# A change to a kernel

A Trainium2 kernel in raw Bass. Each change is traced through the code before it is run; then its result is given, and at the end why.

## The inputs

From the reference program:

~~~python
D_MODEL = 1024
BATCH = 1
SEQ = 128
DEPTH = 2
DEC_BATCH = 1
DEC_SEQ = 512
PAST_LEN = 128
GRID_W = 64
HEAD_DIM = 64
A_HEADS = 8
A_KV_HEADS = 2
B_HEADS = 8
NA_ROWS = 8
NA_COLS = 16
Q_BLOCK = 128
ROPE_THETA = 10000.0
D_INNER = 2 * D_MODEL
SSD_HEAD_DIM = 64
SSD_HEADS = D_INNER // SSD_HEAD_DIM
SSD_GROUPS = 4
SSD_STATE = 128
SSD_CONV = 5
SSD_CHUNK = 128
D_FF = 2816
N_MOD = 9
N_ATTN_LAYERS = (DEPTH + 1) // 2
N_SSD_LAYERS = DEPTH // 2
EPS = 1e-6
A_Q = A_HEADS * HEAD_DIM
A_KV = A_KV_HEADS * HEAD_DIM
B_W = B_HEADS * HEAD_DIM
ATTN_IN = A_Q + 2 * A_KV + 3 * B_W
ATTN_OUT = A_Q + B_W
SSD_BC = SSD_GROUPS * SSD_STATE
SSD_CONV_DIM = D_INNER + 2 * SSD_BC
SSD_IN = D_INNER + SSD_CONV_DIM + 2 * SSD_HEADS
kernel_name = "hybrid_flow_gqa_natten_ssd_macaron"
~~~

The reference program's inputs, by name, type and shape:

~~~text
x_prompt: float32 [1, 128, 1024]
x_sample: float32 [1, 512, 1024]
cache_attn_k: float32 [1, 1, 128, 2, 64]
cache_attn_v: float32 [1, 1, 128, 2, 64]
cache_na_k: float32 [1, 1, 128, 8, 64]
cache_na_v: float32 [1, 1, 128, 8, 64]
state_ssd_fwd: float32 [1, 1, 32, 64, 128]
state_ssd_bwd: float32 [1, 1, 32, 64, 128]
c: float32 [1, 1024]
c_ctx: float32 [1024]
w_mod: float32 [2, 1024, 9216]
b_mod: float32 [2, 9216]
norm_pre: float32 [2, 3, 1024]
norm_post: float32 [2, 3, 1024]
ffn_w_gate: float32 [2, 2, 1024, 2816]
ffn_w_up: float32 [2, 2, 1024, 2816]
ffn_w_down: float32 [2, 2, 2816, 1024]
attn_w_in: float32 [1, 1024, 2304]
attn_w_out: float32 [1, 1024, 1024]
attn_q_norm: float32 [1, 64]
attn_k_norm: float32 [1, 64]
na_rpb: float32 [1, 8, 15, 31]
ssd_w_in: float32 [1, 1024, 5184]
ssd_conv_w: float32 [1, 5, 3072]
ssd_conv_b: float32 [1, 3072]
ssd_dt_bias: float32 [1, 64]
ssd_a_log: float32 [1, 2, 32]
ssd_d: float32 [1, 32]
ssd_norm: float32 [1, 2048]
ssd_w_out: float32 [1, 2048, 1024]
~~~

## The kernel

This version passes the check below. Parts that the changes do not touch are left out, as marked.

~~~python
import concourse.bass as bass
from concourse import mybir
from contextlib import ExitStack
import numpy as np
F32 = mybir.dt.float32
F32R = mybir.dt.float32r
ACT = mybir.ActivationFunctionType
ALU = mybir.AluOpType
AXX = mybir.AxisListType.X
D = 1024
KD = D // 128
CTX, LAT = 128, 512
T = CTX + LAT
# ... lines 14 to 22 left out
HD = 64
BLK = T // 128
ZT, XT, BCT = 16, 16, 8
# ... lines 26 to 39 left out
def phases_of(s):
# ... lines 41 to 48 left out
    return [Phase("sz", s, AHEAD, KD, "F", "sz", freer="act"), Phase("sdt", s, 1, KD, "M", "sdt"),
            Phase("szB", s, ZT - AHEAD, KD, "M", "sz", AHEAD, freer="act"), Phase("sx", s, XT + BCT, KD, "M", "sx"),
            Phase("soutA", s, KD, KD, "M", "soutA"),
            Phase("soutB", s, KD, KD, "L", "soutB")]
def units_of(phases):
    units = []
    for p in phases:
# ... lines 56 to 63 left out
        else:
            order = [*range(XT, p.N), *range(XT)] if p.name == "sx" else range(p.N)
# ... lines 66 to 75 left out
        u.before = [tenant[b] for b in u.banks if b in tenant]
# ... lines 77 to 99 left out
GROUPS, GH = 4, 8
LATE = (4, 3, 2)
PREPASS = [(j, g) for g in range(GROUPS) for j in LATE]
ITEMS = [(j, g) for j in range(BLK) for g in range(GROUPS)]
STATES = [(j, g, 1) for j, g in PREPASS] + [(j, g, w) for j, g in ITEMS for w in ((0, 1) if j == 0 else (0,) if j < BLK - 1 else ())]
# ... lines 105 to 123 left out
        job.before = []
# ... lines 125 to 130 left out
def build(nc, d, subs):
# ... lines 132 to 147 left out
    with ctx:
# ... lines 149 to 190 left out
        vt = at("vt", [128, BLK, 128], 55296)
# ... lines 192 to 206 left out
        xs = at("xs", [128, XT + BCT, T], 0)
# ... lines 208 to 212 left out
        dtt = at("dtt", [128, BLK, 64], 83968)
        da = at("da", [128, BLK, 64], 85248)
        wdt = at("wdt", [128, 2, BLK, 32], 86528)
        cd = at("cd", [128, BLK, 64], 87808)
        dtr = at("dtr", [128, T], 89088)
        cw = at("cw", [128, 24, 6], 91648)
        svec = at("svec", [128, 2 * XT + 64 + 1], 92224)
        dvec, gvec, arow, dtb = svec[:, 0:XT], svec[:, XT:2 * XT], svec[:, 32:96], svec[:, 96:97]
# ... lines 221 to 226 left out
        ec = at("ec", [128, 2, BLK, 32], 89088)
        lndt = at("lndt", [128, BLK, 64], 90368)
        cols_a = mflat[:, 0:1280].rearrange("p (j r) -> p j r", j=BLK)
        cols_d = nbuf[:, T:3 * T].rearrange("p (j r) -> p j r", j=BLK)
# ... lines 231 to 242 left out
        xtok = nbuf[:, 0:1024].rearrange("p (b c) -> p b c", b=2)
        ssq = nbuf[:, 1024:1024 + T]
        rflat = raw[:, :, :].rearrange("p a b -> p (a b)")
        xw = rflat[:, 0:1024].rearrange("p (b c) -> p b c", b=2)
# ... lines 247 to 252 left out
        P = ctx.enter_context(nc.psum_tensor("P", [128, 8, 512], F32))
# ... lines 254 to 337 left out
        wdt_done = sem("wdt_done")
# ... lines 339 to 344 left out
        x_cp = sem("x_cp")
        b_tr = sem("b_tr")
        b_cp = sem("b_cp")
        cb_done = sem("cb_done")
        xw_done = sem("xw_done")
        s_sum = sem("s_sum")
        s_done = sem("s_done")
# ... lines 352 to 354 left out
        m_done = sem("m_done")
# ... lines 356 to 380 left out
        def chunk(j):
            return slice(128 * j, 128 * j + 128)
# ... lines 383 to 393 left out
        def y_bank(i):
            return 7 if ITEMS[i][0] == BLK - 1 and i % 2 else 6
# ... lines 396 to 434 left out
        def _(sp):
# ... lines 436 to 484 left out
            def ssd_states(p):
# ... lines 486 to 491 left out
                for i, (j, g) in enumerate(ITEMS):
                    if i >= 2:
                        sp.wait_ge(y_done, i - 1)
                    sp.dma_start(zin[:, i % 2, :, :], d["zspill"][4 * g:4 * g + 4][:, :, chunk(j)].rearrange("f p t -> p f t")).then_inc(z_back[i % 2], 16)
                    if 1 <= i <= GROUPS:
                        for w in range(2):
                            k = 2 * (i - 1) + w
                            sp.wait_ge(s_done, len(PREPASS) + k + 1)
                            sp.dma_start(d["s_ctx"][w][:, 512 * (i - 1):512 * i], so[:, k % 4, :]).then_inc(st_out[k % 4], 16)
                sp.wait_ge(y_done, len(ITEMS))
# ... lines 502 to 528 left out
        def _(pool):
            G = nc.gpsimd
            def add_square(kind, s, h, k):
                i = added_before(kind, s) + ADDED[kind].index(k)
# ... lines 533 to 537 left out
            def blocks(j, t):
                n = 2 * j + t
                if n == 0:
                    pool.wait_ge(rows_done, 2)
                    pool.wait_ge(unit_done, by_name["soutA", 4].u0)
                    pool.wait_ge(xs_done, XT + BCT + 2)
                if n >= 2:
                    pool.wait_ge(seg_done, 2 * (GROUPS * (j - 1) + 2 * t + 2))
                G.tensor_tensor(rk[t].rearrange("p (h l) -> p h l", h=GH), bc_mid(rk_rows[:, t, chunk(j)], GH), bc_last(hmask, 128),
# ... lines 547 to 551 left out
            def offs(i):
                pool.wait_ge(offm_done, i - GROUPS + 1)
                G.tensor_tensor(toff[:, i % 2, 0:512], toff[:, i % 2, 0:512], toff[:, i % 2, 512:1024], ALU.add).then_inc(off_sum, 1)
            def squares(i):
                j, g = ITEMS[i]
# ... lines 557 to 559 left out
                if g == 0:
                    G.tensor_tensor(ssq[:, chunk(j)], sq4[:, 0:128], sq4[:, 128:256], ALU.add).then_inc(g_add, 1)
                else:
# ... lines 563 to 565 left out
                    G.tensor_tensor(ssq[:, chunk(j)], ssq[:, chunk(j)], sq4[:, 0:128], ALU.add).then_inc(g_add, 1)
            def scan():
                blocks(0, 0)
                blocks(0, 1)
                for i in range(-1, len(ITEMS)):
                    nxt = i + 1
                    if nxt < len(ITEMS):
                        both(nxt, 0)
                        if ITEMS[nxt][0]:
# ... lines 575 to 578 left out
                    if nxt < len(ITEMS):
                        j, g = ITEMS[nxt]
                        if g % 2 and j + 1 < BLK:
                            blocks(j + 1, g // 2)
                squares(len(ITEMS) - 1)
# ... lines 584 to 607 left out
        def _(act):
# ... lines 609 to 614 left out
            def square(kind, s, h, k):
# ... lines 616 to 621 left out
                elif k - 2 in ADDED[kind]:
                    act.wait_ge(ssq_add[h], added_before(kind, s) + ADDED[kind].index(k - 2) + 1)
                elif k - 2 in DIRECT[kind]:
                    act.wait_ge(sq_sum[h], direct_before(kind, s) + DIRECT[kind].index(k - 2) + 1)
                src = x if kind == PRE else ft
                nc.scalar.square(sq_slot(h, k), half(src[:, k, :], h)).then_inc(sq_done[h], 1)
            def post_factor(s, k):
                act.wait_ge(fac_ready, 2 * s + 2)
                act.wait_ge(sq_done[0], KD * norm_no(POST, s) + k + 1)
                for c, t0, t1 in SIDES[0]:
                    ins = nc.scalar.activation(ft[:, k, t0:t1], ft[:, k, t0:t1], ACT.Identity, scale=gp[:, k, c:c + 1])
                ins.then_inc(fac_done, 1)
            def root(kind, s, h):
# ... lines 635 to 638 left out
                else:
                    act.wait_ge(tot_done[h], n)
                    act.wait_ge(consts, 1)
                    nc.scalar.activation(rb[:, h, :], norm_total(kind, s, h), ACT.Ln, bias=eps[:, 0:1], scale=1.0 / D).then_inc(lg_done[h], 1)
                act.wait_ge(lg_done[h], n)
                nc.scalar.activation(rb[:, h, :], rb[:, h, :], ACT.Exp, scale=-0.5).then_inc(rb_ready[h], 1)
# ... lines 645 to 683 left out
            def head_root(k):
# ... lines 685 to 688 left out
                nc.scalar.activation(two(r), P[:, 6:8, 0:C], ACT.Ln, bias=eps[:, 0:1], scale=1.0 / HD).then_inc(hq_log, 1)
                act.wait_ge(hq_log, k + 1)
                nc.scalar.activation(r, r, ACT.Exp, scale=-0.5).then_inc(hq_root, 1)
# ... lines 692 to 700 left out
            def exps(job):
# ... lines 702 to 704 left out
                for h in range(2):
                    act.wait_ge(nm_done, maxima(job, h))
                    nc.scalar.activation(pb[:, i % 2, h, 0:job.n], score(job)[:, h, :], ACT.Exp, bias=st[:, 1, q, h:h + 1],
                                         scale=1.0 if job.kind[0] == "n" else HD ** -0.5,
                                         accum_out=st[:, 2, q, h:h + 1]).then_inc(p_done, 1)
            def shares(job):
                i, q = job.i, job.i % 4
                act.wait_ge(rc_done, i - 15)
                for h in range(2):
                    p = pb[:, i % 2, h, 0:job.n]
                    nc.scalar.activation(p, p, ACT.Copy, scale=st[:, 3, q, h:h + 1]).then_inc(pn_done, 1)
# ... lines 716 to 736 left out
                for i in range(len(jobs) + 1):
                    if i and jobs[i - 1].kind != "gl":
                        shares(jobs[i - 1])
                    if i < len(jobs):
                        exps(jobs[i])
                        if jobs[i].kind == "nl" and jobs[i].b == 3 and jobs[i].t < 2:
                            load_bias(jobs[i].t + 2)
                    if i:
                        turn(jobs[i - 1])
            def convolved(u):
                q, n = u.u - u.p.u0, u.n
                b = q % 2
                if n == 20:
                    for i in range(4):
                        act.wait_ge(z_out[i], 16 * len(z_units[i::4]))
                act.wait_ge(conv_done, q + 3)
                nc.scalar.activation(xs[:, n, 0:CTX], cv[:, b, 0:CTX], ACT.Silu)
                nc.scalar.activation(xs[:, n, CTX:T], cv[:, b, CTX + 4:T + 4], ACT.Silu).then_inc(xs_done, 1)
            def decays(m):
                A = nc.scalar.activation
                if m == 0:
                    act.wait_ge(sp_dve, 1)
                    A(ex[0:64, :], neg[0:64, :], ACT.Exp).then_inc(sp_act, 1)
                    act.wait_ge(sp_dve, 2)
                    A(sp_ln[0:64, :], up[0:64, :], ACT.Ln).then_inc(sp_act, 1)
                    act.wait_ge(ssd_in, 64)
                    A(arow, arow, ACT.Exp).then_inc(sp_act, 1)
                    nc.scalar.copy(identr, ident)
                    nc.scalar.copy(tmaskr, tmask)
                if m == 2:
                    act.wait_ge(dt_floor, 1)
                    A(lndt[:, :, :], lndt[:, :, :], ACT.Ln).then_inc(ln_done, 1)
                if m == 3:
                    act.wait_ge(dec_sum, 1)
                    A(wdt[:, :, :, :], P[:, 6, 0:320].rearrange("p (w j h) -> p w j h", w=2, j=BLK), ACT.Exp).then_inc(dec_exp, 1)
                    A(cd[:, :, :], P[:, 7, 0:320].rearrange("p (j h) -> p j h", j=BLK), ACT.Exp).then_inc(dec_exp, 1)
                if m == 4:
                    act.wait_ge(dec_sum, 2)
                    A(ec[:, :, :, :], P[:, 6, 0:320].rearrange("p (w j h) -> p w j h", w=2, j=BLK), ACT.Exp).then_inc(dec_exp, 1)
                if m in (5, 6):
                    act.wait_ge(rows_sum, m - 4)
                    if m == 6:
                        act.wait_ge(rows_done, 1)
                    nc.scalar.copy(hi_rows.bitcast(F32R), flat(3)[:, 0:T]).then_inc(rows_hi, 1)
            def scan():
                A = nc.scalar.activation
                act.wait_ge(xs_done, XT + BCT + 2)
                for g in range(GROUPS):
                    act.wait_ge(b_tr, g + 1)
                    if g:
                        act.wait_ge(s_sum, len(LATE) * g)
                    nc.scalar.copy(btok[:, 0:128 * len(LATE)], P[:, 5, 0:128 * len(LATE)]).then_inc(b_cp, 1)
                def tokens_of(j):
                    act.wait_ge(b_tr, GROUPS + j + 1)
                    act.wait_ge(s_sum, sum(1 for x in STATES[len(PREPASS):] if x[0] < j) + len(PREPASS))
                    nc.scalar.copy(btok[:, :], P[:, 7, :]).then_inc(b_cp, 1)
                def exps(i, hf):
                    act.wait_ge(seg_done, 2 * i + hf + 1)
                    if i >= 2:
                        act.wait_ge(diag_done, i - 1)
                    A(em[:, i % 2, 512 * hf:512 * hf + 512], P[:, 0, :], ACT.Exp).then_inc(e_done, 1)
# ... lines 798 to 803 stand in the diff
                    if i:
                        act.wait_ge(g_add, i)
                    nc.scalar.square(sq4[:, :].rearrange("p (q l) -> p q l", q=4), xs[:, 4 * g:4 * g + 4, chunk(j)]).then_inc(g_sq, 1)
                for i in range(-1, len(ITEMS)):
                    nxt = i + 1
                    if nxt < len(ITEMS):
                        act.wait_ge(x_tr, len(PREPASS) + nxt + 1)
                        if nxt >= 2:
                            act.wait_ge(diag_done, nxt - 1)
                            act.wait_ge(xw_done, max(n for n, x in enumerate(STATES) if n >= len(PREPASS) and x[0:2] <= ITEMS[nxt - 2]) + 1)
                        nc.scalar.copy(xtok[:, nxt % 2, :], P[:, 2, :]).then_inc(x_cp, 1)
                        exps(nxt, 0)
# ... lines 816 to 824 stand in the diff
                    nc.scalar.copy((xh if f < KD else yh)[:, f % KD, :], xs[:, f, :]).then_inc(y_high, 1)
                for f in range(KD):
                    high_y(f)
                square_y(len(ITEMS) - 1)
                for f in range(KD, ZT):
                    high_y(f)
            for c in range(2):
                for q in range(2):
                    act.wait_ge(cond_spread, 2 * c + q + 1)
                    nc.scalar.activation(sc[c][:, 512 * q:512 * q + 512], P[:, 2 * c + q, :], ACT.Silu).then_inc(silu_c, 1)
                if c == 0:
                    act.wait_ge(cols_in, 16)
                    nc.scalar.activation(cond_cols[:, :, :], cond_cols[:, :, :], ACT.Silu).then_inc(cols_silu, 1)
            for h in range(2):
                act.wait_ge(x_in[h], 16)
                for k in range(KD):
                    square(PRE, 0, h, k)
            root(PRE, 0, 0)
            root(PRE, 0, 1)
            high(units[0])
            for q in range(2):
                act.wait_ge(scale_sum, 1)
                nc.scalar.copy(scale_rows[0:2, 512 * q:512 * q + 512], P[0:2, 4 + q, :]).then_inc(scale_cp, 1)
            high(units[1])
            for k in range(KD):
                shifted(0, 0, k)
                if k == KD - 3:
                    high(units[2])
            for u in units:
                p, s = u.p, u.p.s
                if 2 < u.u + 2 < len(units):
                    high(units[u.u + 2])
                where, i = u.place
                if p.name == "ain" and not where:
                    prepare(i - AHEAD)
                if where == "L0" and i:
                    post_square(s, 0, units[p.u0 + i - 1], i - 1)
                    post_factor(s, i - 1)
                if where == "L1":
                    window0(s, i, (p.name, s))
                if where == "F0" and not s and i in FIRST_NORMED:
                    shifted(0, 1, FIRST_NORMED[i])
                if where == "F0" and s:
                    last = phases_of(s - 1)[-1].name
                    window1(s, i, (last, s - 1))
                if s == 2 and p.name == "guA" and u.u == p.u0 + 2 * AHEAD:
                    act.wait_ge(sc_in, 32)
                    for c in range(2):
                        nc.scalar.activation(sc[c][:, :], sc[c][:, :], ACT.Silu).then_inc(silu_c, 1)
                if p.name in ("guA", "guB") and u.n % 2 == 0:
                    if u.event >= 2:
                        act.wait_ge(hh_done, u.event - 1)
                    act.wait_ge(unit_done, u.u + 1)
                    nc.scalar.activation(tokens(sg[:, u.event % 2, :], u), acc(u), ACT.Silu).then_inc(sg_done, 1)
                elif p.name == "sx":
                    q, n = u.u - p.u0, u.n
                    b = q % 2
                    act.wait_ge(unit_done, u.u + 1)
                    act.wait_ge(conv_done, q + 1)
                    nc.scalar.copy(pad[:, b, 2:2 + CTX], acc(u)[:, 0, 0:CTX])
# ... lines 885 to 890 left out
                elif p.name in ("sz", "szB"):
                    if p.name == "szB":
                        decays(u.n)
                    i, n = z_units.index(u), p.w0 + u.n
# ... lines 895 to 901 left out
                    nc.scalar.activation(z, z, ACT.Copy, scale=gvec[:, n:n + 1]).then_inc(z_scaled, 1)
# ... lines 903 to 914 left out
        def _(dve):
# ... lines 916 to 929 left out
            def update(s, h, pair):
                dve.wait_ge(rb_ready[h], norm_no(POST, s) + 1)
                k = 2 * pair
                scale = rb[:, h, :]
                f2 = ft[:, k:k + 2, C * h:C * h + C]
                if h == 0:
                    dve.wait_ge(fac_done, KD * s + k + 2)
                    me(V.tensor_tensor(f2, f2, bc_mid(scale, 2), ALU.mult))
                else:
                    dve.wait_ge(fac_ready, 2 * s + 2)
                    for j in (k, k + 1):
                        me(V.scalar_tensor_tensor(half(ft[:, j, :], h), half(ft[:, j, :], h), gp[:, j, 1:2], scale,
# ... lines 942 to 984 left out
            def mod_tile(t):
# ... lines 986 to 992 left out
                products = first_products[:, :] if t < KD else nbuf[:, 0:D]
                for c in range(2):
                    if t == 0:
                        dve.wait_ge(silu_c, 2 * c + 2)
                    V.scalar_tensor_tensor(products if c == 0 else w, w, 1.0, sc[c][:, :], ALU.mult, ALU.mult,
# ... lines 998 to 1012 left out
            def prepare(i):
# ... lines 1014 to 1017 left out
                if i == 6:
                    dve.wait_ge(va_tr, 1)
                    V.tensor_copy(vt[:, :, :], flat(3)[:, 0:T].rearrange("p (b c) -> p b c", b=BLK)).then_inc(at_free, 1)
            def front(job):
# ... lines 1022 to 1030 left out
                factor = -1.0 if job.kind[0] == "n" else -HD ** -0.5
# ... lines 1032 to 1073 left out
            def decays(m):
# ... lines 1075 to 1100 left out
                if m == 2:
                    dve.wait_ge(dt_tr, 1)
                    me(V.tensor_copy(dtt[:, :, :], P[:, 7, 0:320].rearrange("p (j h) -> p j h", j=BLK)))
# ... lines 1104 to 1106 left out
                    V.scalar_tensor_tensor(da[:, :, :], dtt[:, :, :], -1.0, bc_mid(arow, BLK), ALU.mult, ALU.mult).then_inc(da_done, 1)
# ... lines 1108 to 1110 left out
                if m == 3:
                    dve.wait_ge(ln_done, 1)
                    for src, dst in ((da, cols_a), (lndt, cols_d)):
                        rows = dst.rearrange("p j (g w k h) -> p j g w k h", g=GROUPS, w=2, k=4)
                        heads = src[:, :, :].rearrange("p j (w g h) -> p j w g h", w=2, g=GROUPS)
                        for w in range(2):
                            for k in range(4):
                                if src is da or k >= 2:
                                    ins = V.tensor_scalar(rows[:, :, :, w, k, :], heads[:, :, w, :, :],
                                                          -1.0 if src is da and k >= 2 else 1.0, None, ALU.mult)
                    ins.then_inc(cols_done, 1)
                    dve.wait_ge(dec_exp, 2)
                    for w in range(2):
                        ins = V.tensor_tensor(wdt[:, w, :, :], wdt[:, w, :, :], dtt[:, :, 32 * w:32 * w + 32], ALU.mult)
                    ins.then_inc(wdt_done, 1)
                if m in (5, 6):
                    t = m - 5
                    rows, hi = rk_rows[:, t, :], hi_rows
                    dve.wait_ge(rows_hi, t + 1)
                    me(V.tensor_scalar(rows, flat(3)[:, 0:T], kmask[:, 0:1], None, ALU.mult))
                    me.wait()
                    me(V.scalar_tensor_tensor(rows, hi, kmask[:, 1:2], rows, ALU.mult, ALU.add))
                    me.wait()
                    me(V.tensor_scalar(lk[:, t, :], rows, kmask[:, 2:3], kmask[:, 3:4], ALU.mult, ALU.add))
                    me.wait()
                    V.tensor_scalar(rows, rows, kmask[:, 3:4], kmask[:, 2:3], ALU.mult, ALU.add).then_inc(rows_done, 1)
            def scan():
                heads = lambda ap: ap.rearrange("p (h q) -> p h q", h=GH)
                def weighted(n, src):
                    j, g, w = STATES[n]
                    if n >= 2:
                        dve.wait_ge(s_sum, n - 1)
                    V.tensor_tensor(heads(xw[:, n % 2, :]), heads(src), bc_last(wdt[:, w, j, GH * g:GH * g + GH], HD),
                                    ALU.mult).then_inc(xw_done, 1)
                def take(n):
                    j, g, w = STATES[n]
                    cols = slice(512 * g, 512 * g + 512)
                    dve.wait_ge(s_sum, n + 1)
                    if j == 0:
                        k = n - len(PREPASS)
                        if k >= 4:
                            dve.wait_ge(st_out[k % 4], 16)
                        V.tensor_copy(so[:, k % 4, :], P[:, 4 if n % 2 else 7, :]).then_inc(s_done, 1)
                        return
                    decay = bc_last(cd[:, j, 32 * w + GH * g:32 * w + GH * g + GH], HD)
                    if w == 0:
                        src = dst = sf[:, cols]
                        bank = 7
                    else:
                        src, dst = sbw[:, j - 1, cols], sbw[:, j - 2, cols]
                        bank = 4 if n % 2 else 7
                    dve.wait_ge(s_done, n) if n else None
                    me(V.tensor_tensor(heads(dst), heads(src), decay, ALU.mult))
                    me.wait()
                    V.tensor_tensor(dst, dst, P[:, bank, :], ALU.add).then_inc(s_done, 1)
                dve.wait_ge(lo_done, by_name["soutA", 4].u0 + 2)
                dve.wait_ge(wdt_done, 1)
                for q in range(len(PREPASS) + 1):
                    if q < len(PREPASS):
                        dve.wait_ge(x_tr, q + 1)
                        weighted(q, P[:, 6 if q % 2 else 2, :])
                    if q:
                        if q == 1:
                            dve.wait_ge(st_in, 32)
                        take(q - 1)
                def products(i, hf):
                    j, g = ITEMS[i]
                    dve.wait_ge(em_add, 2 * i + hf + 1)
                    dve.wait_ge(cb_done, j + 1)
                    m = em[:, i % 2, 512 * hf:512 * hf + 512].rearrange("p (h l) -> p h l", h=4)
                    V.tensor_tensor(m, m, bc_mid(P[:, 3, 128 * g:128 * g + 128], 4), ALU.mult).then_inc(m_done, 1)
                def take_y(i):
                    j, g = ITEMS[i]
                    dve.wait_ge(diag_done, i + 1)
                    for q in range(4):
                        y = xs[:, 4 * g + q, chunk(j)]
                        ins = V.scalar_tensor_tensor(y, y, dvec[:, 4 * g + q:4 * g + q + 1], P[:, y_bank(i), 128 * q:128 * q + 128], ALU.mult, ALU.add)
                    ins.then_inc(y_evac, 1)
                    dve.wait_ge(y_evac, i + 1)
                    dve.wait_ge(z_back[i % 2], 16 * (i // 2 + 1))
                    y = xs[:, 4 * g:4 * g + 4, chunk(j)]
                    V.tensor_tensor(y, y, zin[:, i % 2, :, :], ALU.mult).then_inc(y_done, 1)
                def takes(i):
                    for n, x in enumerate(STATES):
                        if n >= len(PREPASS) and x[0:2] == ITEMS[i]:
                            if x[0]:
                                dve.wait_ge(off_done, i - GROUPS + 1)
                            take(n)
                def low_y(f):
                    h, l = (xh, xl) if f < KD else (yh, yl)
                    k = f % KD
                    dve.wait_ge(y_high, f + 1)
                    if f >= KD:
                        dve.wait_ge(y_split, f - KD + 1)
                    V.tensor_tensor(l[:, k, :], xs[:, f, :], h[:, k, :].bitcast(F32), ALU.subtract).then_inc(y_split, 1)
                for i in range(-1, len(ITEMS)):
                    nxt = i + 1
                    if 0 <= i < GROUPS:
                        takes(i)
                    if nxt < len(ITEMS):
                        j, g = ITEMS[nxt]
                        if j:
                            if nxt < GROUPS + 2:
                                for k in range(2):
                                    dve.wait_ge(st_out[2 * (nxt % 2) + k], 32)
                            if nxt >= GROUPS + 2:
                                dve.wait_ge(diag_done, nxt - 1)
                            dve.wait_ge(off_done, nxt - GROUPS + 1)
                            V.tensor_tensor(toff[:, nxt % 2, :].rearrange("p (w h q) -> p w h q", w=2, h=GH),
                                            P[:, 4:6, :].rearrange("p w (h q) -> p w h q", h=GH),
                                            ec[:, :, j, GH * g:GH * g + GH].rearrange("p w (h o) -> p w h o", o=1).to_broadcast([128, 2, GH, HD]),
# ... lines 1222 to 1228 stand in the diff
                    if i >= GROUPS:
                        takes(i)
                    if i == len(ITEMS) - 1:
                        for f in range(KD):
                            low_y(f)
                    if i >= 0:
                        take_y(i)
                for f in range(KD, ZT):
                    low_y(f)
            def gated_floor():
                dve.wait_ge(g_tot, 1)
                V.tensor_scalar(ey[:, :, :], P[:, 6:8, 0:C], EPS / (128 * ZT), EPS * EPS,
                                ALU.mult, ALU.add).then_inc(g_eps, 1)
            for t in range(KD - 1):
                mod_tile(t)
            low(units[0])
            mod_tile(KD - 1)
            low(units[1])
            dve.wait_ge(in_sem, 16 * 4)
            for h in range(2):
                dve.wait_ge(x_in[h], 16)
            def with_bias(lo, n):
                dve.wait_ge(mod_mac, made(lo + n))
                me(V.tensor_tensor(mod[:, lo:lo + n, :], mod[:, lo:lo + n, :], bmod[:, lo:lo + n, :], ALU.add))
                me.wait()
            def pre_factor(s):
                m0 = SHIFT[s]
                if s:
                    with_bias(m0, 2 * KD)
                else:
                    with_bias(0, KD)
                    dve.wait_ge(scale_tr, 1)
                    me(V.tensor_tensor(mod[:, KD:2 * KD, :], P[:, 3, 0:2 * KD].rearrange("p (t c) -> p t c", c=2), bmod[:, KD:2 * KD, :], ALU.add))
                    me.wait()
                V.scalar_tensor_tensor(ga[:, :, :], mod[:, m0 + KD:m0 + 2 * KD, :], 1.0, npre[:, s, :, :],
                                       ALU.add, ALU.mult).then_inc(fac_ready, 1)
            def post_factor(s):
                m0 = SHIFT[s] + 2 * KD
                with_bias(m0, KD)
                V.scalar_tensor_tensor(gp[:, :, :], mod[:, m0:m0 + KD, :], 1.0 if s % 3 == 1 else 0.5, npost[:, s, :, :],
                                       ALU.mult, ALU.mult).then_inc(fac_ready, 1)
            pre_factor(0)
            for k in range(KD):
                normed(0, 0, k)
                if k:
                    lows(0, 0, k - 1)
                if k == KD - 2:
                    low(units[2])
            lows(0, 0, KD - 1)
            for u in units:
                p, s, n = u.p, u.p.s, u.n
                where, i = u.place
                if where == "L0" and i == 0:
                    post_factor(s)
                    if s < last_sub:
                        pre_factor(s + 1)
                if where == "L1":
                    window0(s, i)
                if where == "F0" and s:
                    window1(s, i)
# ... lines 1289 to 1320 left out
                elif p.name == "ain":
                    if n < 6:
                        ins = V.tensor_copy(tokens(pt[:, n, :], u), acc(u))
                    else:
                        factor = HD ** -0.5 if n < 10 else 1.0
# ... lines 1326 to 1371 left out
        def _(pe):
# ... lines 1373 to 1401 left out
            def first_units(us):
                for u in us:
                    pe.wait_ge(lo_done, u.u + 1)
                for k in range(KD):
                    pe.wait_ge(xn_ready[0], k + 1)
                    for u in us:
                        ins = products(u, k, xh, xl)
                        if k == KD - 1:
                            ins.then_inc(unit_done, 1)
            def products(u, k, rh, rl):
                for w, m in ((wh, rh), (wh, rl), (wl, rh)):
                    for i, h in enumerate(u.hs):
                        ins = nc.tensor.matmul(P[:, u.banks[i], 0:C], w[:, u.u % SPLITS, k * 128:(k + 1) * 128],
                                               m[:, k, C * h:C * h + C],
                                               start=(k == 0 and w is wh and m is rh),
                                               stop=(k == u.p.nk - 1 and w is wl))
                return ins
            def unit(u):
# ... lines 1420 to 1424 left out
                for k in range(p.nk):
# ... lines 1426 to 1450 left out
                    ins = products(u, k, rh, rl)
# ... lines 1452 to 1533 left out
            def prepare(i, tenth, s):
# ... lines 1535 to 1546 left out
                if tenth == 0 and i == 6:
                    pe.wait_ge(at_free, 5)
                    for b in range(BLK):
                        ins = nc.tensor.transpose(flat(3)[:, 128 * b:128 * b + 128], pt[:, 5, 128 * b:128 * b + 128], ident)
                    ins.then_inc(va_tr, 1)
            mm = nc.tensor.matmul
            def decays(place, s):
                if place == (2, 0):
                    pe.wait_ge(sp_dve, 3)
                    pe.wait_ge(xn_ready[1], KD * (s + 1))
                    for j in range(BLK):
                        ins = nc.tensor.transpose(P[:, 7, 64 * j:64 * j + 64], dtr[0:64, chunk(j)], ident[0:64, 0:64])
                    ins.then_inc(dt_tr, 1)
                if place == (3, 0):
                    pe.wait_ge(da_done, 1)
                    for w in range(2):
                        mm(P[:, 6, 160 * w:160 * w + 160].rearrange("p (j h) -> p j h", j=BLK), tri[:, 2 + w, :],
                           da[:, :, 32 * w:32 * w + 32], start=True, stop=True)
                    mm(P[:, 7, 0:320], ones[:, :], da[:, :, :].rearrange("p j h -> p (j h)"), start=True, stop=True).then_inc(dec_sum, 1)
                if place == (4, 0):
                    pe.wait_ge(dec_exp, 2)
                    for w in range(2):
                        ins = mm(P[:, 6, 160 * w:160 * w + 160].rearrange("p (j h) -> p j h", j=BLK), tri[:, w, :],
                                 da[:, :, 32 * w:32 * w + 32], start=True, stop=True)
                    ins.then_inc(dec_sum, 1)
                if place in ((5, 0), (6, 5)):
                    t = place[0] - 5
                    pe.wait_ge(cols_done, 1)
                    if t == 0:
                        pe.wait_ge(dec_exp, 3)
                    else:
                        pe.wait_ge(rows_done, 1)
                    for j in range(BLK):
                        for r in range(4):
                            c = 128 * t + 32 * r
                            rows = flat(3)[32 * r:32 * r + 32, chunk(j)]
                            mm(rows, cols_d[:, j, c:c + 32], ident, start=True, stop=False)
                            ins = mm(rows, cols_a[:, j, c:c + 32], tri[:, r % 2, :], start=False, stop=True)
                    ins.then_inc(rows_sum, 1)
            def scan(last):
                pe.wait_ge(freed["dve"], last.freed)
                pe.wait_ge(rows_done, 2)
                def turn_x(j, g, bank):
                    for q in range(4):
                        ins = nc.tensor.transpose(P[:, bank, 128 * q:128 * q + 128], xs[:, 4 * g + q, chunk(j)], ident)
                    ins.then_inc(x_tr, 1)
                def turn_b(j, bank):
                    for g in range(GROUPS):
                        ins = nc.tensor.transpose(P[:, bank, 128 * g:128 * g + 128], xs[:, XT + g, chunk(j)], ident)
                    ins.then_inc(b_tr, 1)
                def state(n, bank):
                    j, g, w = STATES[n]
                    pe.wait_ge(xw_done, n + 1)
                    c = LATE.index(j) if n < len(PREPASS) else g
                    mm(P[:, bank, :], btok[:, 128 * c:128 * c + 128], xw[:, n % 2, :], start=True, stop=True).then_inc(s_sum, 1)
                def turn_late(g):
                    for c, j in enumerate(LATE):
                        ins = nc.tensor.transpose(P[:, 5, 128 * c:128 * c + 128], xs[:, XT + g, chunk(j)], ident)
                    ins.then_inc(b_tr, 1)
                for q in range(len(PREPASS) + 1):
                    if q < len(PREPASS):
                        j, g = PREPASS[q]
                        pe.wait_ge(xs_done, BCT + 4 * g + 4 + 2)
                        if q >= 2:
                            pe.wait_ge(xw_done, q - 1)
                        turn_x(j, g, 6 if q % 2 else 2)
                        if q == 0:
                            turn_late(0)
                    if q:
                        pe.wait_ge(b_cp, (q - 1) // len(LATE) + 1)
                        if q >= 3:
                            pe.wait_ge(s_done, q - 2)
                        state(q - 1, 7 if q % 2 else 4)
                        if q % len(LATE) == 0 and q < len(PREPASS):
                            turn_late(PREPASS[q][1])
                def products(j):
                    if j:
                        pe.wait_ge(m_done, 2 * GROUPS * j)
                    for g in range(GROUPS):
                        ins = mm(P[:, 3, 128 * g:128 * g + 128], xs[:, XT + g, chunk(j)], xs[:, XT + 4 + g, chunk(j)], start=True, stop=True)
                    ins.then_inc(cb_done, 1)
                def segments(i, hf):
                    j, g = ITEMS[i]
                    t = g // 2
                    pe.wait_ge(rk_done, 2 * j + t + 1)
                    if i or hf:
                        pe.wait_ge(e_done, 2 * (2 * i + hf))
                    for w in range(2):
                        r = 64 * (g % 2) + 32 * w
                        mm(P[:, w, :], lk[r:r + 32, t, chunk(j)], rk[t][r:r + 32, 512 * hf:512 * hf + 512], start=True, stop=False)
                    for w in range(2):
                        ins = mm(P[:, w, :].rearrange("p (h l) -> p h l", h=4), identr, bc_mid(tmaskr[:, w, :], 4),
                                 start=False, stop=True)
                    ins.then_inc(seg_done, 1)
                def states_of(i):
                    j, g = ITEMS[i]
                    for n, x in enumerate(STATES):
                        if n >= len(PREPASS) and x[0:2] == (j, g):
                            pe.wait_ge(b_cp, GROUPS + j + 1)
                            pe.wait_ge(s_done, n - 1 if j == 0 else n)
                            state(n, 4 if j == 0 and n % 2 else 7)
                for i in range(-1, len(ITEMS)):
                    nxt = i + 1
                    if 0 <= i < GROUPS:
                        states_of(i)
                    if nxt < len(ITEMS):
                        j, g = ITEMS[nxt]
                        if nxt == 0:
                            pe.wait_ge(xw_done, len(PREPASS))
# ... lines 1656 to 1663 stand in the diff
                                pe.wait_ge(s_done, len(PREPASS) + 2 * GROUPS)
                            else:
                                pe.wait_ge(offm_done, nxt - GROUPS)
                            pe.wait_ge(st_in, 32)
                            if j >= 2:
                                pe.wait_ge(s_done, nxt + GROUPS + len(PREPASS) - 3)
                            for w in range(2):
# ... lines 1671 to 1681 stand in the diff
                            pe.wait_ge(y_evac, i - 1 if y_bank(i) != y_bank(i - 1) and i >= 2 else i)
                        if j:
                            pe.wait_ge(off_sum, i - GROUPS + 1)
                        for q in range(4):
                            pair = [(P[64 * v:64 * v + 64, y_bank(i), 128 * q:128 * q + 128], 2 * q + v) for v in range(2)]
                            for out, h in pair:
                                ins = mm(out, xtok[:, i % 2, 64 * h:64 * h + 64], em[:, i % 2, 128 * h:128 * h + 128], start=True, stop=(j == 0))
                            if j:
# ... lines 1690 to 1699 stand in the diff
                    ins = mm(P[:, 6 + h, 0:C], ones[:, :], ssq[:, C * h:C * h + C], start=True, stop=True)
                ins.then_inc(g_tot, 1)
            def scale(k):
                pe.wait_ge(scale_in[k], 16)
                for b in range(2):
                    ins = mm(P[0:2, 4 + b, :], cond_cols[:, k, :], wscale[:, k, 512 * b:512 * b + 512], start=(k == 0), stop=(k == KD - 1))
                if k == KD - 1:
                    ins.then_inc(scale_sum, 1)
            pe.wait_ge(rows_in, 16)
            for q in range(4):
                mm(P[:, q, :], ones[0:1, :], cond_rows[0:1, 512 * q:512 * q + 512], start=True, stop=True).then_inc(cond_spread, 1)
            pe.wait_ge(cols_silu, 1)
            scale(0)
            for h in range(2):
                for k in range(KD):
                    total(PRE, 0, h, k)
                scale(h + 1)
            for k in range(3, KD):
                scale(k)
            pe.wait_ge(scale_cp, 2)
            pe.wait_ge(in_sem, 16 * 4)
            pe.wait_ge(silu_c, 4)
            for t in range(KD):
                ins = mm(P[:, 3, 2 * t:2 * t + 2], scale_rows[0:2, 128 * t:128 * t + 128], ident[0:2, 0:2], start=True, stop=True)
            ins.then_inc(scale_tr, 1)
            first_units(units[0:2])
            for u in units:
                if u.u >= 2:
                    unit(u)
                if u.p.name == "ain" and u.u == u.p.u1 - 1:
                    attention(u.p)
                if u.p.name == "sx" and u.u == u.p.u1 - 1:
                    scan(u)
            total(POST, last_sub, 1, KD - 1)
def constants():
    i = np.arange(128)
    rot = np.zeros((128, 128), np.float32)
    for o in range(0, 128, 32):
        for q in range(16):
            rot[o + 16 + q, o + q] = -1.0
            rot[o + q, o + 16 + q] = 1.0
    return np.concatenate([np.eye(128), (i[:, None] // 64 == i[None] // 64), rot], 1).astype(np.float32)
def rotary_tables():
    t = np.arange(LAT, dtype=np.int32)
    inv = (1.0 / (np.float32(10000.0) ** (np.arange(16, dtype=np.float32) / np.float32(16)))).astype(np.float32)
    f = np.arange(128)
    pos = np.where((f[:, None] % 64) < 32, t[None] // 64, t[None] % 64).astype(np.float32)
    ang = (pos * inv[f % 16][:, None]).astype(np.float32)
    return np.stack([np.cos(ang), np.sin(ang)], 1).astype(np.float32)
def neighbourhood_tables(rpb):
    r, c = np.arange(8), np.arange(16)
    out = np.full((HEADS, 16, 8, 3, 32, 8), NEG, np.float32)
    for w, (q0, k0) in enumerate(((0, 0), (16, 8), (48, 32))):
        first = np.clip(q0 + c - 8, 0, 48)
        for i in range(16):
            for j in range(32):
                if first[i] <= k0 + j < first[i] + 16:
                    dc = k0 + j - q0 - i + 15
                    out[:, i, :, w, j, :] = rpb[:, r[None, :] - r[:, None] + 7, dc]
    return out.reshape(4, 2, 128, 3, 256).transpose(0, 2, 1, 3, 4).reshape(4, 128, 6 * 256)
def kernel(**inp):
# ... lines 1761 to 1769 left out
    I = {k: np.asarray(v) for k, v in inp.items()}
# ... lines 1771 to 1792 left out
    pair = lambda a: a.reshape(2, 4, HD, -1).transpose(1, 0, 2, 3).reshape(8 * HD, -1)
# ... lines 1794 to 1802 left out
    cdim = 128 * (XT + BCT)
# ... lines 1804 to 1809 left out
    put("cw", conv.reshape(6, XT + BCT, 128).transpose(2, 1, 0))
    per_tile = lambda a: a.reshape(XT, 128).T
    put("svec", np.concatenate([per_tile(np.repeat(I["ssd_d"][0], HD)), per_tile(I["ssd_norm"][0]),
# ... lines 1813 to 1829 left out
    cut = lambda a, h: a.reshape(1, 1, CTX, h, HD)
    out = (y[None, :CTX], y[None, CTX:], cut(kv[:, 0:128], 2), cut(kv[:, 128:256], 2), cut(kv[:, 256:768], 8),
           cut(kv[:, 768:1280], 8))
    return out + tuple(r["s_ctx_d"][w].T.reshape(1, 1, 32, HD, 128) for w in range(2))
SUBS = (0, 1, 2, 3, 4, 5)
~~~

## The check

Each version is built for the chip and then run in the instruction-level simulator with its race detector on. The run must end, and the outputs must be finite and agree with the reference within bounds. A version can fail by a data race, a semaphore race, a deadlock, NaN or inf, wrong values, a read of memory that it has not written, or a refusal by the build. The simulator fills memory that was never written with NaN and refuses most reads of bytes that still belong to an earlier tile.

## Change 1, to the kernel above

~~~diff
--- before.py
+++ after.py
@@ -798,6 +798,15 @@
                     if i or hf:
                         act.wait_ge(em_add, 2 * i + hf)
                     A(eb, P[:, 1, :], ACT.Exp).then_inc(e_done, 1)
+                def weighted(i):
+                    j, g = ITEMS[i]
+                    n = STATES.index((j, g, 0))
+                    act.wait_ge(x_cp, i + 1)
+                    act.wait_ge(wdt_done, 1)
+                    act.wait_ge(s_sum, n - 1)
+                    for q in range(GH):
+                        ins = A(xw[:, n % 2, HD * q:HD * q + HD], xtok[:, i % 2, HD * q:HD * q + HD], ACT.Copy, scale=wdt[:, 0, j, GH * g + q:GH * g + q + 1])
+                    ins.then_inc(xw_done, 1)
                 def square_y(i):
                     j, g = ITEMS[i]
                     act.wait_ge(y_done, i + 1)
@@ -816,9 +825,13 @@
                     if i >= 1:
                         square_y(i - 1)
                     if nxt < len(ITEMS):
+                        if i > 0 and ITEMS[i][1] == 0 and ITEMS[i][0] < BLK - 1:
+                            tokens_of(ITEMS[i][0])
+                        if 0 < ITEMS[nxt][0] < BLK - 1:
+                            weighted(nxt)
                         exps(nxt, 1)
-                        if ITEMS[nxt][1] == 0 and ITEMS[nxt][0] < BLK - 1:
-                            tokens_of(ITEMS[nxt][0])
+                        if nxt == 0:
+                            tokens_of(0)
                 def high_y(f):
                     act.wait_ge(y_done, GROUPS * (BLK - 1) + f // 4 + 1)
                     act.wait_ge(off_done, len(ITEMS) - GROUPS)
@@ -1222,7 +1235,7 @@
                                             ALU.mult).then_inc(offm_done, 1)
                         products(nxt, 0)
                         for n, x in enumerate(STATES):
-                            if n >= len(PREPASS) and x[0:2] == (j, g):
+                            if n >= len(PREPASS) and x[0:2] == (j, g) and j == 0:
                                 dve.wait_ge(x_cp, nxt + 1)
                                 weighted(n, xtok[:, nxt % 2, :])
                         products(nxt, 1)
@@ -1656,8 +1669,8 @@
                         else:
                             pe.wait_ge(x_cp, nxt)
                         turn_x(j, g, 2)
-                        if g == 0:
-                            products(j)
+                        if nxt == 0:
+                            products(0)
                         segments(nxt, 0)
                         if j:
                             if nxt == GROUPS:
@@ -1671,11 +1684,17 @@
                                 ins = mm(P[:, 4 + w, :], xs[:, XT + 4 + g, chunk(j)], (sf if w == 0 else sbw[:, j - 1, :])[:, 512 * g:512 * g + 512],
                                          start=True, stop=True)
                             ins.then_inc(off_done, 1)
+                        if i > 0 and ITEMS[i][1] == 0 and ITEMS[i][0] < BLK - 1:
+                            j = ITEMS[i][0]
+                            pe.wait_ge(s_done, len(PREPASS) + sum(1 for x in STATES[len(PREPASS):] if x[0] < j))
+                            turn_b(j, 7)
                         segments(nxt, 1)
                     if i >= 0:
                         j, g = ITEMS[i]
                         if j:
                             states_of(i)
+                        if nxt < len(ITEMS) and ITEMS[nxt][1] == 0:
+                            products(ITEMS[nxt][0])
                         pe.wait_ge(m_done, 2 * i + 2)
                         pe.wait_ge(x_cp, i + 1)
                         if i:
@@ -1690,10 +1709,9 @@
                                 for out, h in pair:
                                     ins = mm(out, toff[:, i % 2, 64 * h:64 * h + 64], ident, start=False, stop=True)
                         ins.then_inc(diag_done, 1)
-                    if nxt < len(ITEMS) and ITEMS[nxt][1] == 0 and ITEMS[nxt][0] < BLK - 1:
-                        j = ITEMS[nxt][0]
-                        pe.wait_ge(s_done, len(PREPASS) + sum(1 for x in STATES[len(PREPASS):] if x[0] < j))
-                        turn_b(j, 7)
+                    if nxt == 0:
+                        pe.wait_ge(s_done, len(PREPASS))
+                        turn_b(0, 7)
             def gated_totals():
                 pe.wait_ge(g_add, len(ITEMS))
                 for h in range(2):
~~~

### Trace

1. The diff, hunk by hunk.
- Hunk 1 adds a scalar `weighted(i)`: eight Copy activations from `xtok` to `xw[:, n % 2]`, scaled by a `wdt` column. It waits on `x_cp`, `wdt_done`, `s_sum` and increments `xw_done`.
- Hunk 2 calls it for chunks 1 to 3 and moves `tokens_of(j)` (bank 7 to `btok`, `b_tr`, `b_cp`) from trip i=4j-1 to trip 4j, ahead of `exps(nxt, 1)`.
- Hunk 3 keeps the vector `weighted` for j == 0 only, so `xw_done` has two producers.
- Hunks 4 and 5 move PE `products(j)` (bank 3, `m_done`, `cb_done`) from before `segments(nxt, 0)` to after `segments(nxt, 1)` and `states_of(i)`. They also move `turn_b(j, 7)` into trip 4j.
- Hunk 6 leaves only `turn_b(0, 7)` at the end of trip -1.

2. Numbers. PREPASS has 12 entries and ITEMS has 20 (j = i // 4). STATES: n=0..11 prepass; item i=0..3 has n=12+2i and 13+2i; item i=4..15 has n=i+16 (20..31). The vector engine raises `xw_done` to 20, and the scalar engine carries it from 21 to 32.

3. Is `products(0)` issued twice? `if nxt == 0: products(0)` runs in trip -1. The new call lies under `if i >= 0`, where nxt is at least 1, so it fires only for nxt = 4, 8, 12, 16. `cb_done` still reaches j+1 after `products(j)`, five increments in all.

4. The position of `products(1)`. In trip i=3 the PE queue reads: `states_of(3)`, `turn_x`, `segments(4, 0)`, the off matmuls, `segments(4, 1)`, `products(1)`, the diagonal matmuls of item 3. Before the change `products(1)` stood ahead of `segments(4, 0)`. Does anything that `segments(4, 1)` waits for now depend on `cb_done` = 2?
- `segments(4, 1)` waits `pe.wait_ge(e_done, 2 * (2 * i + hf))` = 18, the two increments of scalar `exps(4, 0)`.
- `exps(4, 0)` waits `seg_done` 9, `diag_done` 3 (PE trip 2) and `em_add` 8, the Pool add for (3, 1). That add belongs to Pool trip 2. The body of `both` is left out.
- Between `exps(4, 0)` and the previous trip the scalar engine waits `x_tr` 17, `diag_done` 3 and `xw_done` 18 (states 16, 17 of item 2), all raised earlier.
- `segments(4, 1)` also waits `rk_done` 3, from `blocks(1, 0)` in Pool trip 0.
So PE reaches `products(1)` without any vector work of item 4. Its own wait, `m_done` 8, comes from vector `products(3, 1)` in vector trip 2. Vector trip 3 blocks in `products(4, 0)` on `cb_done` 2 and is released there. The diagonal of item 3 then needs `m_done` 8, `x_cp` 4, `y_evac` 3 (vector trip 2). No cycle forms at j=1.

5. The same at trip 7 (nxt=8), where `states_of(7)` precedes `products(2)`. `states_of(7)` has n=23 and waits `b_cp` 6, `s_done` 23, `xw_done` 24.
- `s_done` 23 is `take(22)`, in `takes(6)` of vector trip 6, before the block on `cb_done` 3 in trip 7.
- `xw_done` 24 is scalar `weighted(7)` in trip 6; it waits `s_sum` 22 = `state(21)`, PE trip 5.
- `m_done` 16 is vector `products(7, 1)`, trip 6.
All three precede the vector block. Bank 3 is overwritten only after `m_done` 16, the last read for chunk 1. Trip 15 repeats this with `s_done` 31, `xw_done` 32, `m_done` 32, `cb_done` 5.

6. The moved `turn_b(1, 7)`, PE trip 4. It waits `s_done` 12+8 = 20, `take(19)` in vector trip 3 at the top, `takes(3)`. The last read of bank 7 is `take(18)`, covered by that value. Scalar `tokens_of(1)` in trip 4 waits `b_tr` 6 and `s_sum` 20, so `btok` is overwritten after `state(19)` has read it. `states_of(4)` follows in the same PE trip and waits `b_cp` 6 before writing bank 7. Can scalar trip 4 stall before `tokens_of(1)`? It waits `diag_done` 4 (PE trip 3), `seg_done` 11, `em_add` 10 (needs `exps(4, 1)`, trip 3), and `square_y(3)` waits `y_done` 4. `take_y(3)` ends vector trip 3, behind `products(4, 1)`, which needs `em_add` 10 and `cb_done` 2, both from trip 3 work. It closes.

7. `turn_b(2, 7)`, PE trip 8, waits `s_done` 24 = `take(23)` in vector trip 7. That stands behind `products(8, 0)` and `products(8, 1)`, needing `cb_done` 3 (PE trip 7) and `em_add` 18 from `exps(8, 1)`, scalar trip 7, after `weighted(8)` with `s_sum` 23 (PE trip 6). Every link points backward. `turn_b(3, 7)` waits 28 and shifts the same chain by four.

8. Can `xw_done` be met by the wrong engine? The last vector increments are 19 and 20 (states 18, 19, vector trip 2). The first scalar one is `weighted(4)`, n=20, scalar trip 3, which waits `act.wait_ge(s_sum, n - 1)` = 19. `s_sum` 19 is `state(18)`, which itself waited only `xw_done` 19. That line alone leaves increment 20 unordered with increment 21, while `state(19)` waits `xw_done` 20. A second path must be sought.
- `weighted(4)` waits `x_cp` 5, the copy of bank 2 in scalar trip 3, which waited `x_tr` 17.
- `x_tr` 17 is raised by the last transpose of `turn_x` for nxt=4 in PE trip 3.
- On the PE queue `states_of(3)` comes first in that trip, and its `state(19)` executes `pe.wait_ge(xw_done, 20)` before `turn_x` is issued.
The PE has therefore passed the wait for 20 before the scalar engine can increment, so only the vector increment can meet it. From 21 on there is one producer. The scalar wait on `xw_done` for nxt=5 is 20, for nxt=6 is 21, and matches the item whose `xtok` slot is reused.

9. Accesses of the new `weighted`. Slot `xw[:, 0]` for n=20 was last read by `state(18)`; `s_sum` 19 covers its completion, and that matmul waited for the vector write of the slot. For n=31, `s_sum` 30 covers `state(29)`. `xtok[:, i % 2]` is written on the same engine and read after `x_cp` i+1, a completion increment. `wdt` is read after `wdt_done` 1. The scale is a `[128, 1]` fp32 SBUF column, index at most 8·3+7 = 31 of 32, j at most 3. The Trainium skill, "ScalarE activation tables: per-element evaluation and per-set limits", allows a per-partition SBUF pointer as scale but notes that Copy gets its own operand handling; the form Copy with a column scale is the one `shares` builds. The eight writes are disjoint 64-column slices, and the product equals the vector version with w=0. Only the eighth carries the increment, on a strict FIFO queue.

10. The removed vector `weighted` took `x_cp` and `s_sum` waits with it. `take(n)` has its own `s_sum` n+1, and vector code does not otherwise read `xtok`. Bank 7 is also `y_bank` for items 17 and 19; their matmuls follow `y_evac` waits that come after `take(31)` in vector trip 15.

11. Weighing. No wait cycle, unordered access or illegal operand was found in the printed lines. The riskiest new item is the scalar increment of `xw_done` to 21 beside the vector increment to 20, closed by `act.wait_ge(x_cp, i + 1)` through `x_tr` 17 and the PE wait in `state(19)`. Next is the late `products(j)`, closed by `pe.wait_ge(m_done, 2 * GROUPS * j)`. The Pool loop is partly left out. The forecast is a pass.

Verdict before the run: it passes the check (chance of passing: 80 in 100).

### Result

The version passed the check. It also gave the right result on a Trainium2 chip.

## Why change 1 passed

A near version failed with a data race:

~~~text
PsumBankConflict: PSUM bank conflict (core 0): DVE READ(P) and the earlier PE WRITE(P) both use PSUM bank 3, partitions 0-31, and nothing orders them: the earlier instruction is PE instruction #13774 and engine DVE is only synchronized with PE instructions through #13763.
Prior Instruction I-27031 :  PE Matmult out=[dt.float32@P_set+1664:[[4096, 128], [1, 128]]] in=[dt.float32@xs_75_set+13440:[[15360, 128], [1, 128]], dt.float32@xs_75_set+10880:[[15360, 128], [1, 128]]] start_tensor_calc=True stop_tensor_calc=True tile_size=(128, 128) tile_position=(0, 0)  update:S[cb_done]++1
[cut]
~~~

From that version to this one:

~~~diff
--- before.py
+++ after.py
@@ -1190,5 +1190,5 @@
                     j, g = ITEMS[i]
                     dve.wait_ge(em_add, 2 * i + hf + 1)
-                    dve.wait_ge(cb_done, i + 1)
+                    dve.wait_ge(cb_done, j + 1)
                     m = em[:, i % 2, 512 * hf:512 * hf + 512].rearrange("p (h l) -> p h l", h=4)
                     V.tensor_tensor(m, m, bc_mid(P[:, 3, 128 * g:128 * g + 128], 4), ALU.mult).then_inc(m_done, 1)
@@ -1633,9 +1633,10 @@
                         if q % len(LATE) == 0 and q < len(PREPASS):
                             turn_late(PREPASS[q][1])
-                def products(i):
-                    j, g = ITEMS[i]
+                def products(j):
                     if j:
-                        pe.wait_ge(m_done, 2 * (i - GROUPS + 1))
-                    mm(P[:, 3, 128 * g:128 * g + 128], xs[:, XT + g, chunk(j)], xs[:, XT + 4 + g, chunk(j)], start=True, stop=True).then_inc(cb_done, 1)
+                        pe.wait_ge(m_done, 2 * GROUPS * j)
+                    for g in range(GROUPS):
+                        ins = mm(P[:, 3, 128 * g:128 * g + 128], xs[:, XT + g, chunk(j)], xs[:, XT + 4 + g, chunk(j)], start=True, stop=True)
+                    ins.then_inc(cb_done, 1)
                 def segments(i, hf):
                     j, g = ITEMS[i]
@@ -1669,5 +1670,6 @@
                             pe.wait_ge(x_cp, nxt)
                         turn_x(j, g, 2)
-                        products(nxt)
+                        if nxt == 0:
+                            products(0)
                         segments(nxt, 0)
                         if j:
@@ -1692,4 +1694,6 @@
                         if j:
                             states_of(i)
+                        if nxt < len(ITEMS) and ITEMS[nxt][1] == 0:
+                            products(ITEMS[nxt][0])
                         pe.wait_ge(m_done, 2 * i + 2)
                         pe.wait_ge(x_cp, i + 1)
~~~

The change moves PE `products(j)`, which overwrites bank 3, late into trip 4j-1. It could most easily break there, because vector `products(i, hf)` reads `P[:, 3, 128 * g:128 * g + 128]` for every item. The guard is `pe.wait_ge(m_done, 2 * GROUPS * j)`: for j=1 that is 8, every vector read of chunk 0. The next vector read waits for `cb_done` j+1, raised by the last of the four matmuls. The two engines never hold bank 3 together.

The near version wrote one 128-column slice per item and waited `2 * (i - GROUPS + 1)`, and nothing at j=0. That orders a write only after the reads of the same columns. The message's prior matmul, `P_set+1664` = 3·512+128 and `xs_75_set+10880` = 17·640, is item 1 (j=0, g=1). The message does not print the vector read. It is likely item 0's read of columns 0 to 127, which waited for `cb_done` 1 only.

The deciding rule comes from the Trainium skill, "PSUM — Partial Sum Buffer": two engines collide on one bank and quadrant even at disjoint columns, so guards go by bank. The message agrees. That page reports error status 1004 and wrong read data on the chip; the near version on a chip is not run.

The trace in hindsight. The forecast was right. Steps 4 and 5 decided it: `m_done` 8, 16 and 32 precede the overwrites of bank 3 for j=1, 2 and 4 (j=3, which the trace skips, waits for 24 in the same way), and step 3 counts `cb_done` to j+1. Step 8's ordering of the two `xw_done` producers through `x_tr` 17 and `state(19)` recounts correctly. The trace did not state the rule that guards go by bank and quadrant, not by column. Steps 4, 6 and 7 rested on left-out Pool lines (`both`, `em_add`, `rk_done` 3); the scan's `exps` and `take_y` are printed in full, partly in the diff. The result settles those doubts, and that Copy with a `wdt` column as scale builds and gave right values on the chip.

To carry over. When a change moves or splits matmuls that write a PSUM bank another engine reads, check that the wait before the write covers every earlier read of that bank and quadrant, not only reads of the same columns. Check also that the reader's wait covers every write into the bank that can be in flight.
